# A change to a kernel

A Trainium2 kernel in Tile. Each change is traced through the code before it is run; then its result is given, and at the end why.

## The inputs

From the reference program:

~~~python
D_MODEL = 1024
BATCH = 1
SEQ = 1024
DEPTH = 1
HEAD_DIM = 64
FOX_HEADS = 8
NSA_HEADS = 8
NSA_KV_GROUPS = 2
NSA_REP = NSA_HEADS // NSA_KV_GROUPS
CMP_BLOCK = 32
CMP_STRIDE = 16
CMP_HIDDEN = 256
SLC_BLOCK = 64
SLC_TOPK = 16
WINDOW = 512
Q_BLOCK = 128
REL_BUCKETS = 32
REL_MAX_DIST = 128
D_FF = 4 * D_MODEL
RMS_EPS = 1e-6
NEG_INF = -1e30
FORCED_SCORE = 1e4
SCALE = HEAD_DIM ** -0.5
FOX_W = FOX_HEADS * HEAD_DIM
NSA_W = NSA_HEADS * HEAD_DIM
KV_W = NSA_KV_GROUPS * HEAD_DIM
IN_SPLITS = (FOX_W, FOX_W, FOX_W, FOX_HEADS,
             NSA_W, KV_W, KV_W, KV_W, KV_W, KV_W, KV_W, 3 * NSA_HEADS,
             D_MODEL, D_MODEL)
IN_WIDTH = sum(IN_SPLITS)
kernel_name = "hybrid_fox_nsa_gated_block"
_drawn_inputs = setup_inputs
def setup_inputs(seed: int = 0) -> dict:
    key = jax.random.key(seed)
    ks = jax.random.split(key, 20)
    def w(k, shape, fan_in):
        return jax.random.normal(k, shape, jnp.float32) * fan_in ** -0.5
    def gain(k, shape):
        return 1.0 + 0.05 * jax.random.normal(k, shape, jnp.float32)
    nrm = lambda k, shape: jax.random.normal(k, shape, jnp.float32)
    L = DEPTH
    return {
        "x": nrm(ks[0], (BATCH, SEQ, D_MODEL)),
        "rel_bias_table": 0.5 * nrm(ks[1], (REL_BUCKETS, NSA_HEADS)),
        "g_attn": gain(ks[2], (L, D_MODEL)),
        "w_in": w(ks[3], (L, D_MODEL, IN_WIDTH), D_MODEL),
        "b_forget": 3.0 + 0.5 * nrm(ks[4], (L, FOX_HEADS)),
        "cmp_pe_k": 0.5 * nrm(ks[5], (L, CMP_BLOCK, HEAD_DIM)),
        "cmp_w1_k": w(ks[6], (L, CMP_BLOCK * HEAD_DIM, CMP_HIDDEN), CMP_BLOCK * HEAD_DIM),
        "cmp_w2_k": w(ks[7], (L, CMP_HIDDEN, HEAD_DIM), CMP_HIDDEN),
        "cmp_pe_v": 0.5 * nrm(ks[8], (L, CMP_BLOCK, HEAD_DIM)),
        "cmp_w1_v": w(ks[9], (L, CMP_BLOCK * HEAD_DIM, CMP_HIDDEN), CMP_BLOCK * HEAD_DIM),
        "cmp_w2_v": w(ks[10], (L, CMP_HIDDEN, HEAD_DIM), CMP_HIDDEN),
        "w_br_fox": w(ks[11], (L, FOX_W, D_MODEL), FOX_W),
        "w_br_nsa": w(ks[12], (L, NSA_W, D_MODEL), NSA_W),
        "w_out": w(ks[13], (L, D_MODEL, D_MODEL), D_MODEL),
        "g_mlp": gain(ks[14], (L, D_MODEL)),
        "w_ff1": w(ks[15], (L, D_MODEL, D_FF), D_MODEL),
        "w_ff2": w(ks[16], (L, D_FF, D_MODEL), D_FF),
        "g_final": gain(ks[17], (D_MODEL,)),
    }
def setup_inputs(seed=0):
    import zlib
    import numpy as np
    out = dict(_drawn_inputs(seed))
    spreads = {}
    factors = {'g_attn': 3.498, 'cmp_pe_k': 7.772}
    for name, (base, spread) in spreads.items():
        noise = np.random.default_rng([zlib.crc32(name.encode()), seed]).standard_normal(out[name].shape)
        drawn = base * np.exp(spread * noise) if base else spread * noise
        out[name] = __import__('jax').numpy.asarray(drawn.astype(out[name].dtype))
    for name, factor in factors.items():
        out[name] = (out[name] * factor).astype(out[name].dtype)
    return out
~~~

## The kernel

This version passes the check below. Parts that the changes do not touch are left out, as marked.

~~~python
import math
from contextlib import ExitStack, nullcontext
import numpy as np
import concourse.bass as bass
import concourse.tile as tile
from concourse import mybir
from concourse.masks import make_identity
F32 = mybir.dt.float32
FR = mybir.dt.float32r
BF = mybir.dt.bfloat16
AF = mybir.ActivationFunctionType
OP = mybir.AluOpType
PSUM = bass.MemoryType.PSUM
DRAM = bass.MemoryType.DRAM
P = 128
T = 1024
D = 1024
NT = 8
H = 512
HD = 64
NH = 8
# ... lines 22 to 28 left out
HUGE = 3.0e38
O_FQ, O_FK, O_FV, O_FL = 0, 512, 1024, 1536
O_NQ, O_KC, O_VC, O_KS, O_VS, O_KW, O_VW = 1544, 2056, 2184, 2312, 2440, 2568, 2696
O_NG, O_GA, O_GB = 2824, 2848, 3872
# ... lines 33 to 49 left out
class Steps:
    def __init__(self):
        self.steps, self.late, self.ws = [], [], []
    def add(self, cost, fn, w=None):
        if w is not None:
            self.ws.append((len(self.steps), w))
        self.steps.append((cost, fn))
        if cost:
            for e in self.late:
                e[0] -= cost
            while self.late and self.late[0][0] <= 0:
                _, c, f, w = self.late.pop(0)
                self.add(c, f, w)
    def after(self, wait, cost, fn, w=None):
# ... lines 64 to 68 left out
    def flush(self):
        while self.late:
            _, c, f, w = self.late.pop(0)
            self.add(c, f, w)
def interleave(a, b, lead=1.0):
    ta = sum(c for c, _ in a) or 1
    tb = sum(c for c, _ in b) or 1
    out, i, j, ca, cb = [], 0, 0, 0, 0
    while i < len(a) or j < len(b):
# ... lines 78 to 86 left out
def run(steps):
    for _, f in steps:
# ... lines 89 to 91 left out
class Kernel:
    def __init__(self, ctx, tc, a, out):
        self.ctx, self.tc, self.nc, self.a, self.out = ctx, tc, tc.nc, a, out
        self.w_in = a["w_in"]
        self.wq, self.seq, self.wpos, self.wloaded, self.wdone = [], [], {}, [], []
    def pools(self):
        tc, ctx = self.tc, self.ctx
        self.cp = ctx.enter_context(tc.tile_pool(name="const", bufs=1))
        self.small = ctx.enter_context(tc.tile_pool(name="small", bufs=2))
        self.dp = ctx.enter_context(tc.tile_pool(name="dram", bufs=1, space=DRAM))
        self.ps = ctx.enter_context(tc.tile_pool(name="ps", bufs=1, space=PSUM))
        self.wp = ctx.enter_context(tc.tile_pool(name="wp", bufs=2))
        self.big = ctx.enter_context(tc.tile_pool(name="big", bufs=4))
        self.accs = self.ps.tile([P, H], F32, tag="A", bufs=1, name="accs")
        self.an = 0
    def psS(self, name):
        return self.ps.tile([P, H], F32, tag="S", bufs=3, name=name)
    def psT(self, name):
# ... lines 110 to 113 left out
    def psP(self, name):
        return self.ps.tile([P, H], F32, tag="Pj", bufs=2, name=name)
    def mm(self, *a, **k):
        self.last = self.nc.tensor.matmul(*a, **k)
    def tr(self, *a, **k):
        self.last = self.nc.tensor.transpose(*a, **k)
    def wadd(self, parts, name, shape=(8, P), pool=None, gates=False, now=False):
        self.wq.append((parts, name, shape, pool, gates))
        if now:
            self.place(len(self.wq) - 1)
        return len(self.wq) - 1
    def place(self, w):
        if w not in self.wpos:
            self.wpos[w] = len(self.seq)
            self.seq.append(w)
    def commit(self, st):
        st.flush()
        for _, w in sorted(st.ws):
# ... lines 132 to 138 stand in the diff
            for sl, src in parts:
                self.nc.sync.dma_start(raw if sl is None else raw[:, :, sl], src)
            self.wloaded.append(raw)
    def wsplit(self, n):
        nc = self.nc
        while len(self.wdone) <= min(n, len(self.seq) - 1, self.wcap):
            m = len(self.wdone)
            _, name, shape, pool, gates = self.wq[self.seq[m]]
            raw = self.wloaded[m]
            if gates:
                st = self.wgate
                nc.scalar.copy(st[:, :, 0:32], raw)
                nc.vector.tensor_sub(st[:, :, 32:64], raw, st[:, :, 0:32].bitcast(F32))
                self.wdone.append((st, None))
                continue
            p, t, b = (pool() if callable(pool) else pool) or (self.wp, "w", self.SPL)
            th, tl = (t, t) if callable(pool) else (t + "h", t + "l")
            hi = p.tile([P, *shape], FR, tag=th, bufs=b, name=f"wh_{name}")
            lo = p.tile([P, *shape], FR, tag=tl, bufs=b, name=f"wl_{name}")
            nc.scalar.copy(hi, raw)
            nc.vector.tensor_sub(lo, raw, hi.bitcast(F32))
            self.wdone.append((hi, lo))
# ... lines 161 to 166 stand in the diff
        self.wload(n + 1)
        self.wsplit(n)
        self.wload(n + self.RAW)
        self.wsplit(n + 1)
        self.wload(n + 1 + self.RAW)
        return self.wdone[n]
    def wcols(self, c0, n=P):
        return self.w_in[:, c0:c0 + n].rearrange("(k p) c -> p k c", p=P)
    def idents(self):
        nc, cp = self.nc, self.cp
        self.idn = cp.tile([P, P], F32, name="idn")
        make_identity(nc, self.idn)
        self.zero = cp.tile([P, P], F32, name="zero")
        nc.gpsimd.memset(self.zero, 0.0)
    def consts(self):
        nc, cp, a, tmp = self.nc, self.cp, self.a, self.att
        self.idb = cp.tile([P, P], BF, name="idb")
        nc.vector.tensor_copy(self.idb, self.idn)
        m = tmp.tile([P, 256], F32, tag="ot", bufs=3, name="cmask")[:, 0:P]
        nc.gpsimd.memset(m, 0.0)
        nc.gpsimd.affine_select(out=m, in_=m, compare_op=OP.is_ge, fill=BIG, base=0,
# ... lines 188 to 192 left out
        nc.gpsimd.affine_select(out=self.rv, in_=self.rv, compare_op=OP.is_ge, fill=0.0, base=-31,
                                pattern=[[0, 1]], channel_multiplier=1)
        rows = tmp.tile([32, P], F32, tag="ot", bufs=3, name="rows")
# ... lines 196 to 203 left out
    def rstd(self, xt, junk, name):
# ... lines 205 to 208 left out
        nc.scalar.activation(s, ss, AF.Sqrt, scale=1.0 / D, bias=self.eps)
        v = sp.tile([P, 1], F32, tag="v", name="v_" + name)
        nc.vector.tensor_scalar(v, ss, 1.0 / D, EPS, op0=OP.mult, op1=OP.add)
        return self.newton(s, v, name)
    def newton(self, s, v, name):
# ... lines 214 to 217 left out
        nc.vector.scalar_tensor_tensor(t, y, v, y, OP.mult, OP.mult)
        nc.vector.tensor_scalar(t, t, -0.5, 1.5, op0=OP.mult, op1=OP.add)
# ... lines 220 to 222 left out
    def big_tile(self, name, dtype=FR):
        return self.big.tile([P, 8, H], dtype, tag="big", name=name)
    def norm(self, x, y, g, junk, name):
        r = self.rstd(x, junk, name)
        for c in range(2):
            cs = slice(c * H, c * H + H)
            self.normed = self.nc.vector.scalar_tensor_tensor(y[c], x[:, cs], r, g[c], OP.mult, OP.mult).ins
    def turn_tile(self, y, half, j, name, psf=None):
        nc = self.nc
        hi, lo = self.hT[half]
        def one(c):
            pt = (psf or self.psT)(f"tn_{name}_{c}")
# ... lines 235 to 237 left out
            dh, dl = (t[:, 4 * c:4 * c + 4, j * P:(j + 1) * P] for t in (hi, lo))
            self.turned = [nc.scalar.copy(dh, pv).ins,
                           nc.vector.tensor_sub(dl, pv, dh.bitcast(F32)).ins]
        return [(4 * TR, lambda c=c: one(c)) for c in range(2)]
    def proj(self, st, n, half, name, done, psf=None, parts=1):
# ... lines 243 to 245 left out
        def part(q, i):
            hi, lo = self.wget(n)
            if q == 0 and i == 0:
                box["ps"] = (psf or self.psP)(f"{name}_{half}")
            c = slice(q * w_, q * w_ + w_)
            hh, hl = self.hT[half]
            mm = [(w, h, k) for w, h in ((lo, hh), (hi, hl), (hi, hh)) for k in range(8)]
            for m in range(4 * i, 4 * i + 4):
                w, h, k = mm[m]
                self.mm(box["ps"][:, c], w[:, k, :], h[:, k, c], start=m == 0, stop=m == 23)
            if q == parts - 1 and i == 5:
                done(box["ps"])
# ... lines 258 to 261 left out
    def proj_half(self, st, n, half, name, done, psf=None):
# ... lines 263 to 266 left out
    def phase_a(self, qs):
        nc, tc, x, fp = self.nc, self.tc, self.a["x"], self.att
        self.hT = [(self.big_tile(f"hTh{h}"), self.big_tile(f"hTl{h}")) for h in range(2)]
# ... lines 270 to 283 left out
        for _ in range(self.WARM):
# ... lines 285 to 291 left out
        self.wgate = self.wp.tile([P, 8, P], FR, tag="wh", bufs=self.SPL, name="wh_g")
# ... lines 293 to 301 left out
        def tile_(i, y):
            return self.turn_tile(y, i // 4, i % 4, f"a{i}", None if i else self.psS)
        def split(steps, at):
            tot, c, k, out = sum(c for c, _ in steps), 0.0, 0, [[]]
            for e in steps:
                if k < len(at) and c >= at[k] * tot:
                    k += 1
                    out.append([])
                out[-1].append(e)
                c += e[0]
            return out
# ... lines 313 to 339 left out
    def gates(self, st):
# ... lines 341 to 344 left out
        def mats(half, q, nq):
            w, _ = self.wget(n)
# ... lines 347 to 425 left out
        for half in range(2):
            st[2].after(st[2].wait() + self.BACK * (1 - half), 4 * 60, lambda half=half: ahead(back, half))
    BACK = 7000
    def rel_tables(self):
        nc, fp, a = self.nc, self.att, self.a
        tmp = fp.tile([P, T], F32, tag="P1", bufs=2, name="reltmp")
# ... lines 432 to 443 left out
        u = fp.tile([8, 2048], F32, tag="V", bufs=2, name="u")
# ... lines 445 to 464 left out
    def q_pair(self, st, c0, name, out, bufs, psf=None):
        nc = self.nc
        n = self.wadd([(None, self.wcols(c0))], name)
        def done(half, ps):
            if half == 0:
                out["q"] = [self.att.tile([P, T], FR, tag="Q", bufs=bufs, name=f"Q{name}_{j}") for j in range(2)]
            c = slice(half * H, half * H + H)
            for j, q in enumerate(out["q"]):
                own = slice(64 * j, 64 * j + 64)
                oth = slice(64 - 64 * j, 128 - 64 * j)
                nc.scalar.activation(q[own, c], ps[own], AF.Copy, scale=-SCALE)
                nc.vector.scalar_tensor_tensor(q[oth, c], ps[own], -SCALE, q[own, c].bitcast(F32),
                                               OP.mult, OP.subtract)
        for half in range(2):
            self.proj_half(st, n, half, name, lambda ps, half=half: done(half, ps), psf)
    def k_pair(self, st, parts, name, alloc, late=None):
# ... lines 481 to 483 left out
        def done(half, ps):
            if half == 0:
                box["k"] = alloc()
            c = slice(half * H, half * H + H)
            for j, (kk, ll) in enumerate(box["k"]):
                own = slice(64 * j, 64 * j + 64)
                oth = slice(64 - 64 * j, 128 - 64 * j)
                nc.scalar.copy(kk[own, c], ps[own])
                nc.scalar.copy(kk[oth, c], ps[own])
                nc.vector.tensor_sub(ll[own, c], ps[own], kk[own, c].bitcast(F32))
                nc.gpsimd.tensor_scalar(ll[oth, c], ll[own, c].bitcast(F32), 1.0, 1.0, op0=OP.mult, op1=OP.mult)
        for half in range(2):
# ... lines 496 to 502 left out
    def v_pair(self, st, parts, name, out, bufs, psf=None, pool=None):
# ... lines 504 to 506 left out
        def done(half, ps):
            if half == 0:
                out["v"] = self.att.tile([P, NT, 2, P], FR, tag="V", bufs=bufs, name=f"V{name}")
            vt = self.att.tile([P, H], F32, tag="vt", bufs=self.VT, name=f"vt{name}{half}")
            nc.scalar.copy(vt, ps)
            box[half] = vt
        def turn(half):
# ... lines 514 to 518 left out
            dst = out["v"][:, half * 4:half * 4 + 4]
            nc.scalar.copy(dst[:, :, :, 0:HD], pv)
            nc.vector.tensor_sub(dst[:, :, :, HD:P], pv, dst[:, :, :, 0:HD].bitcast(F32))
        for half in range(2):
# ... lines 523 to 527 left out
    def compress(self, st, c0, w1, w2, pecol, name, last):
# ... lines 529 to 533 left out
        def done(half, ps):
            if half == 0:
                box["eb"] = self.att.tile([P, 2, T], F32, tag="K", bufs=4, name=f"e_{name}")
                box["e"] = box["eb"][:, 0].rearrange("p (g m) -> p g m", g=2)
            pv = ps.rearrange("p (m s) -> p m s", s=2)
            for g in range(2):
                for s in range(2):
                    nc.scalar.copy(box["e"][64 * s:64 * s + 64, g, half * 256:half * 256 + 256],
                                   pv[64 * g:64 * g + 64, :, s])
        def blocks(th):
            raw = box["eb"][:, 1, 0:1008].rearrange("p (t c) -> p t c", t=8)
            for g in range(2):
                src = box["e"][:, g, :]
                nc.vector.tensor_tensor(
                    raw[:, :, g * NC:(g + 1) * NC],
                    ap(src, 8 * th, [src.ap[0], [1, 8], [8, NC]]),
                    self.cols[:, pecol + 8 * th:pecol + 8 * th + 8].unsqueeze(2).to_broadcast([P, 8, NC]), OP.add)
            kt = self.att.tile([P, 2, 8, P], FR, tag="K", bufs=4, name=f"bs_{name}{th}")
            nc.scalar.copy(kt[:, 0, :, 0:126], raw)
            nc.vector.tensor_sub(kt[:, 1, :, 0:126], raw, kt[:, 0, :, 0:126].bitcast(F32))
            box["b", th] = kt
        def mats(r):
            if r == 0:
                box["ph"] = self.psP(f"{name}h")
            bh, bl = box["b", r // 2][:, 0], box["b", r // 2][:, 1]
            wh, wl = self.wget(ns[r])
            i = 0
            for x, w in ((bl, wh), (bh, wl), (bh, wh)):
                for t in range(4):
                    self.mm(box["ph"][0:126, 0:256], x[:, r % 2 * 4 + t, 0:126], w[:, t, :],
# ... lines 564 to 567 left out
            if r == 3:
                sg = self.att.tile([126, 256], F32, tag="c1", bufs=3, name=f"sg_{name}")
                ph = box["ph"][0:126, 0:256]
                nc.scalar.activation(sg, ph, AF.Tanh, scale=0.5)
                nc.vector.tensor_scalar(sg, sg, 0.5, 0.5, op0=OP.mult, op1=OP.add)
                nc.vector.tensor_mul(sg, ph, sg)
                box["sg"] = sg
        def turn():
            pt = self.psP(f"hT_{name}")
# ... lines 577 to 585 left out
        for half in range(2):
            self.proj_half(st, n, half, name, lambda ps, half=half: done(half, ps))
# ... lines 588 to 592 left out
        s1.after(s1.wait() + self.CW[1], 8 * 60, lambda: last(*box["hw"]))
    def compress_kv(self, st, between):
        nc, a, cp = self.nc, self.a, self.cp
        self.kcmp = cp.tile([P, 2, 2, CPAD], FR, name="kcmp")
        self.vcmp = cp.tile([P, 2, P], FR, name="vcmp")
# ... lines 598 to 601 left out
        st[0].add(0, clear)
        def keys(hid, w2s):
            pk = self.psP("kcT")
            for k in range(2):
                self.mm(pk[:, 0:126], w2s[:, k].rearrange("p r d -> p (r d)"), hid[:, k, :],
                                 start=k == 0, stop=k == 1)
            pv = pk[:, 0:126].rearrange("p (g c) -> p g c", g=2)
            nc.scalar.copy(self.kcmp[:, :, 0, 0:NC], pv)
            nc.vector.tensor_sub(self.kcmp[:, :, 1, 0:NC], pv, self.kcmp[:, :, 0, 0:NC].bitcast(F32))
        def values(hid, w2s):
            for g in range(2):
                pw = self.psP(f"vcm{g}")
                for k in range(2):
                    self.mm(pw[0:NC, 0:HD], hid[:, k, g * NC:(g + 1) * NC], w2s[:, k, 0, :],
                                     start=k == 0, stop=k == 1)
                nc.scalar.copy(self.vcmp[0:NC, g, 0:HD], pw[0:NC, 0:HD])
                nc.vector.tensor_sub(self.vcmp[0:NC, g, HD:P], pw[0:NC, 0:HD],
                                     self.vcmp[0:NC, g, 0:HD].bitcast(F32))
                nc.gpsimd.tensor_scalar(self.vcmp[CPAD:P, g], self.vcmp[0:CPAD, g].bitcast(F32), 1.0, 1.0,
                                        op0=OP.mult, op1=OP.mult)
        self.compress(st, O_KC, a["cmp_w1_k"], a["cmp_w2_k"], 0, "kc", keys)
        between()
        self.compress(st, O_VC, a["cmp_w1_v"], a["cmp_w2_v"], 16, "vc", values)
        between()
    def branch_gate(self, st, c0, f, dst):
        nc = self.nc
        n = self.wadd([(None, self.wcols(c0 + f * P))], f"g{c0}_{f}")
        def done(half, ps):
            s = self.att.tile([P, H], F32, tag="vt", bufs=self.VT, name=f"sg{c0}_{f}{half}")
            nc.scalar.activation(s, ps, AF.Tanh, scale=0.5)
            nc.gpsimd.tensor_scalar(s, s, 0.5, 0.5, op0=OP.mult, op1=OP.add)
# ... lines 633 to 638 stand in the diff
        out, c = [], 0
        for j in range(k):
            e = n if j == k - 1 else c + min(H, -(-(n - c) // (k - j) // 64) * 64)
            out.append((c, e))
            c = e
        return out
    def scores(self, steps, qf, kf, i, off, spans, name, done, diag=False):
        nc = self.nc
        n = spans[-1][1]
        mins = {}
        pcs = self.pieces(n)
        def piece(pj):
            c, e = pcs[pj]
            q = qf()[:, i * P:(i + 1) * P]
            kk, ll = kf()
            ps = self.psS(f"s{name}_{pj}")
            last = diag and e == n
            self.mm(ps[:, 0:e - c], q, ll[:, off + c:off + e], start=True, stop=False)
            self.mm(ps[:, 0:e - c], q, kk[:, off + c:off + e], start=False, stop=not last)
            if last:
                self.mm(ps[:, e - c - P:e - c], self.idb, self.maskb, start=False, stop=True)
            for si, (s0, s1, grp, bias, dst) in enumerate(spans):
                lo, hi = max(s0, c), min(s1, e)
                if lo >= hi:
                    continue
                m = self.small.tile([P, 1], F32, tag="m", bufs=12, name=f"m{name}_{pj}{si}")
                nc.vector.tensor_tensor_reduce(
                    out=dst()[:, lo - s0:hi - s0], in0=ps[:, lo - c:hi - c], in1=bias()[:, lo - s0:hi - s0],
                    scale=1.0, scalar=mins.get(grp, HUGE), op0=OP.add, op1=OP.min, accum_out=m)
                mins[grp] = m
            if pj == len(pcs) - 1:
                done(mins)
        for pj, (c, e) in enumerate(pcs):
            steps.append((2 * max(e - c, 256) / 2.4, lambda pj=pj: piece(pj)))
    def softmax(self, p, nm, name, gate=None):
        nc, sp = self.nc, self.small
        den = sp.tile([P, 1], F32, tag="den", bufs=8, name=f"den{name}")
        nc.scalar.activation(p, p, AF.Exp, bias=nm, scale=-1.0, accum_out=den)
        r = sp.tile([P, 1], F32, tag="rd", bufs=8, name=f"rd{name}")
        nc.vector.reciprocal(r, den)
        nc.gpsimd.tensor_scalar(p, p, r, 1.0 if gate is None else gate, op0=OP.mult, op1=OP.mult)
    def turn(self, blocks, dst, name, fold=None):
        nc = self.nc
        pt = self.psT(f"pt{name}")
        for j, b in enumerate(blocks):
            self.tr(pt[:, j * P:(j + 1) * P], b, self.idn)
        n = len(blocks) * P
        th, tl = dst
        if fold is not None:
            up, dn = th[0:HD, fold], th[HD:P, fold]
            nc.scalar.copy(up, pt[0:HD, fold])
            nc.vector.tensor_sub(dn, pt[0:HD, fold], up.bitcast(F32))
            rest = slice(0, fold.start) if fold.start else slice(fold.stop, n)
            if rest.start == rest.stop:
                return
            src, th, tl = pt[:, rest], th[:, rest], tl[:, rest]
        else:
            src = pt[:, 0:n]
        if len(th.shape) == 3:
            src = src.rearrange("p (a b) -> p a b", b=th.shape[2])
        nc.scalar.copy(th, src)
        nc.vector.tensor_sub(tl, src, th.bitcast(F32))
    def finish(self, pa, dst, j, q0, name):
        nc = self.nc
        own = slice(64 * j, 64 * j + 64)
        oth = slice(64 - 64 * j, 128 - 64 * j)
        t = self.att.tile([P, 256], F32, tag="ot", bufs=3, name=f"ot{name}")
        nc.scalar.copy(t[own], pa[oth])
        nc.vector.tensor_add(t[own], pa[own], t[own])
        if dst is not None:
            nc.sync.dma_start(dst[:, q0:q0 + 256], t[own])
            return
        on, c = self.on[q0 // H], slice(q0 % H, q0 % H + 256)
        nc.scalar.copy(on[own, 3, c], t[own])
        nc.vector.tensor_sub(on[own, 7, c], t[own], on[own, 3, c].bitcast(F32))
    def pt_tile(self, name):
        t = self.att.tile([P, 2, H], FR, tag="PT", bufs=3, name=f"PT{name}")
# ... lines 716 to 720 left out
    def pv(self, chunks, acc_name, done):
# ... lines 722 to 751 left out
    def fox_unit(self, h, g, qf, kf, vf):
# ... lines 753 to 761 left out
        for x, i in enumerate((2 * g, 2 * g + 1)):
            n = P * (i + 1)
            nm = f"f{h}_{i}"
            def dst(x=x, nm=nm):
# ... lines 766 to 788 left out
        dst = self.of_d[h * HD:(h + 1) * HD, :]
# ... lines 790 to 800 left out
    def nsa_unit(self, h, g, qf, ksf, kwf, vf):
# ... lines 802 to 852 left out
        pairs = [(lambda t=t: vs(t), lambda t=t: [sb(0, t), sb(1, t)]) for t in range(0, a + 1)]
# ... lines 854 to 890 left out
        dst = self.on_d[h * HD:(h + 1) * HD, :] if h < NH - 1 else None
# ... lines 892 to 895 left out
    def order(self, h):
        return self.gorder4 if h == 4 else self.gorder
    LAT = 2000.0
    def attend(self, units, feed, holds=(), calls={}):
        cum = [0.0]
        for c, _ in feed:
# ... lines 902 to 909 left out
        def rate():
            done, lo, hi = cum[self.fed], 0.0, 1e9
            for t, kind, c in bounds:
                slope = (c - done) / max(t - self.att_ns, 500.0)
                if kind == 0 and c > done:
                    if slope > hi:
                        return hi
                    lo = max(lo, slope)
                elif kind == 1 and c >= done and t > self.att_ns:
                    if slope < lo:
                        return lo
                    hi = min(hi, slope)
            return lo
# ... lines 923 to 925 left out
        def one():
            self.owed -= cum[self.fed + 1] - cum[self.fed]
            self.fed += 1
            while len(trail) > 1 and trail[1][0] <= self.att_ns - self.SLACK:
                trail.pop(0)
            if trail and trail[0][0] <= self.att_ns - self.SLACK:
                with self.tc.issue_after(trail[0][1]):
# ... lines 933 to 935 left out
        def emit(steps):
            for c, f in steps:
# ... lines 938 to 940 left out
                if c:
                    trail.append((self.att_ns, self.last.ins))
                self.owed += c * rate()
                while free() and self.owed >= 0.5 * (cum[self.fed + 1] - cum[self.fed]):
                    one()
        prev, mark = [], 0.0
        for self.unit, (s1, s2, k) in enumerate(units + [([], [], len(feed))]):
            while self.fed < k:
# ... lines 949 to 951 left out
            while prev and free() and self.att_ns + cum[self.fed] - mark < (self.LAT if self.unit > 1 else self.LAT1):
                one()
            both = interleave(s1, prev, self.LEAD)
            at = max([i for i, x in enumerate(both) if any(x is y for y in s1)], default=-1) + 1
            emit(both[:at])
            mark = self.att_ns + cum[self.fed]
            emit(both[at:])
# ... lines 959 to 963 left out
    def attention(self):
# ... lines 965 to 969 left out
        def fox_qkv(st, p):
            out = {}
            def alloc():
                kt = [self.att.tile([P, 2, T], FR, tag="K", bufs=4, name=f"Kf{p}_{j}") for j in range(2)]
                out["k"] = [(x[:, 0], x[:, 1]) for x in kt]
                return out["k"]
            psf = self.psS if len(st) == 4 else None
            self.k_pair(st, [(None, self.wcols(O_FK + p * P))], f"fk{p}", alloc)
            self.q_pair(st, O_FQ + p * P, f"fq{p}", out, 4, psf)
            self.v_pair(st, [(None, self.wcols(O_FV + p * P))], f"fv{p}", out, 2, psf,
                        (lambda: (self.att, "PT", 3)) if psf else None)
            return out
        qs4, f1 = [Steps() for _ in range(4)], Steps()
        self.early = {n: lambda: (self.att, "Q", 4) for n in ("fq0", "fv0")}
        self.gates(qs4)
        pairs = [fox_qkv(qs4, 0)]
        for st in qs4:
            self.commit(st)
        gl = [(O_GA, f, self.ga_d) for f in range(8)] + [(O_GB, f, self.gb_d) for f in range(8)]
        dl, holds = [0], []
        for p in range(1, 4):
            holds.append((len(f1.steps), 8 * (p - 1)))
            pairs.append(fox_qkv((f1,), p))
            f1.flush()
            dl.append(len(f1.steps))
# ... lines 995 to 1000 stand in the diff
        def nsa_k(st, g, late=None):
            out = kvs[g]
            def alloc():
                kst = self.att.tile([P, 2, CPAD + T], FR, tag="KS", bufs=1, name=f"ks{g}")
                kwt = self.att.tile([P, 2, T], FR, tag="KW", bufs=1, name=f"kw{g}")
                for x in range(2):
                    nc.gpsimd.tensor_scalar(kst[:, x, 0:CPAD], self.kcmp[:, g, x, :].bitcast(F32), 1.0, 1.0,
                                            op0=OP.mult, op1=OP.mult)
                out["ks"] = (kst[:, 0], kst[:, 1])
                out["kw"] = (kwt[:, 0], kwt[:, 1])
                return [(kst[:, 0, CPAD:], kst[:, 1, CPAD:]), out["kw"]]
            self.k_pair((st,), two(g, O_KS, O_KW), f"nk{g}", alloc, late)
        def nsa_v(st, g):
            self.v_pair((st,), two(g, O_VS, O_VW), f"nv{g}", kvs[g], 2)
        def nsa_q(st, p):
            out = {}
            self.q_pair((st,), O_NQ + p * P, f"nq{p}", out, 4, None if p else self.psS)
# ... lines 1018 to 1025 left out
        while len(gl) > self.NGATE:
            self.branch_gate((f2,), *gl.pop(0))
# ... lines 1028 to 1041 left out
        while len(gl) > 2:
            self.branch_gate((f2,), *gl.pop(0))
        fa, fb = Steps(), Steps()
        while gl:
            self.branch_gate((fa, fb), *gl.pop(0))
# ... lines 1047 to 1050 left out
        f2.add(0, self.load_of)
        base = len(f2.steps)
        f2.ws += [(base + i, w) for i, w in fb.ws]
        f2.steps += fb.steps
        holds2.append((len(f2.steps), 17))
        f2.add(0, lambda: self.load_on((0, 1)))
        due[28] = len(f2.steps)
        base = len(f2.steps)
        self.branch_fox(f2)
        at = base + self.ON2
        f2.ws = [(i + (i >= at), w) for i, w in f2.ws]
        f2.steps.insert(at, (0, lambda: self.load_on((2,))))
        holds2.append((at, 25))
        self.commit(f2)
# ... lines 1065 to 1070 stand in the diff
                u = self.rel_tables()
            for q, st in enumerate(qs4[2:]):
                if q:
                    with tc.issue_after(self.logs):
                        self.rel_table_y(u)
# ... lines 1076 to 1082 stand in the diff
                for g in self.gorder:
# ... lines 1084 to 1089 stand in the diff
            self.wcmp = np_.tile([P, NH, 120], F32, tag="wcmp", bufs=1, name="wcmp")
            for x in range(8):
                nc.sync.dma_start(self.wcmp[16 * x:16 * x + 16],
                                  ap(self.y_d, 7 - x, [[128, 16], [2048, NH], [1, 120]]))
            run(f0.steps)
            units = []
            for h in range(NH):
                o, j, kv = qs[h // 2], h % 2, kvs[h // 4]
                for g in self.order(h):
                    units.append((*self.nsa_unit(h, g, lambda o=o, j=j: o["q"][j], lambda kv=kv: kv["ks"],
                                                 lambda kv=kv: kv["kw"], lambda kv=kv: kv["v"]),
                                  due[4 * h + self.order(h).index(g)]))
            tail, k = 0.0, len(f2.steps)
            while tail < self.LEAVE:
# ... lines 1104 to 1114 left out
    def load_o(self, tiles, src, js, name):
        nc = self.nc
        for j in js:
            r = slice(0, HD if name == "on" and j == 3 else P)
            for half, t in enumerate(tiles):
                raw = self.att.tile([P, H], F32, tag="vt", bufs=self.VT, name=f"or{name}{half}{j}")
                nc.sync.dma_start(raw[r], src[j * P:j * P + r.stop, half * H:(half + 1) * H])
                nc.scalar.copy(t[r, j], raw[r])
                nc.gpsimd.tensor_sub(t[r, 4 + j], raw[r], t[r, j].bitcast(F32))
# ... lines 1124 to 1127 left out
    def branch(self, st, wa, stage, name, of, done, wide=False):
        nc = self.nc
        for f2 in range(4):
            n = self.wadd([(None, wa[:, f2 * 256:f2 * 256 + 256].rearrange("(k p) c -> p k c", p=P))],
                          f"br{name}{f2}", shape=(4, 256))
            for fx in range(2):
                for half in range(2):
                    f = 2 * f2 + fx
                    box = {}
                    def part(i, f=f, fx=fx, half=half, n=n, box=box):
                        hi, lo = self.wget(n)
                        if i == 0:
                            box["sg"] = stage(f, half)
                            psf = self.psS if wide and (2 * f + half) % 5 > 1 else self.psP
                            box["ps"] = psf(f"br{name}{f}{half}")
                        o = of()[half]
                        mm = [(w, k + d) for ks in ((0, 1, 2), (3,)) for w, d in ((lo, 0), (hi, 4), (hi, 0))
                              for k in ks]
                        for m in range(6 * i, 6 * i + 6):
                            w, k = mm[m]
                            self.mm(box["ps"], w[:, k % 4, fx * P:(fx + 1) * P], o[:, k],
                                             start=m == 0, stop=m == 11)
                        if i == 1:
                            done(f, half, box["ps"], box["sg"])
                    for i in range(2):
                        st.add(6 * MM, lambda i=i, part=part: part(i), n)
    def branch_fox(self, st):
        nc = self.nc
        def done(f, half, ps, sg):
            nc.vector.tensor_mul(sg, ps, sg)
            nc.sync.dma_start(self.ga_d[f * P:(f + 1) * P, half * H:(half + 1) * H], sg)
        box = {}
        def stage(f, half):
            if f < self.FST:
                sg = self.att.tile([P, H], F32, tag="vt", bufs=self.VT, name=f"msf{f}{half}")
            else:
                if not box:
                    box["t"] = self.att.tile([P, 4, H], F32, tag="V", bufs=2, name="msf")
# ... lines 1166 to 1168 left out
        self.branch(st, self.a["w_br_fox"], stage, "f", lambda: self.of, done)
    def load_of(self):
        self.of = [self.big_tile(f"of{half}") for half in range(2)]
        self.load_o(self.of, self.of_d, range(4), "of")
    def merge(self):
# ... lines 1174 to 1182 left out
        def done(f, half, ps, sg):
            sg, pf = sg
            nc.vector.tensor_mul(sg, ps, sg)
            nc.vector.tensor_add(sg, sg, pf)
            if mrg[half] is None:
                mrg[half] = (hx_tile(f"mh{half}") if half else self.big_tile("mh0"), hx_tile(f"ml{half}"))
            th, tl = (t[:, f] for t in mrg[half])
            nc.scalar.copy(th, sg)
            nc.vector.tensor_sub(tl, sg, th.bitcast(F32))
# ... lines 1192 to 1216 left out
        def wpart(acc, xx, w, k0, t, first, last):
            hi, lo = self.wget(w)
# ... lines 1219 to 1230 left out
                junk = dest("t1" if th else "b11", j, self.big_tile, whole=True)
# ... lines 1232 to 1236 left out
        def wout(r):
# ... lines 1238 to 1240 left out
            def part(n, i):
                u, ch = blocks[n]
                mine = [x for x in range(8) if blocks[x][1] == ch]
                first, last = n == mine[0], n == mine[-1]
                if first:
                    wide = (i < 2, ch == 1, ch == 0)[r]
                    acc[ch, i] = (self.psS if wide else self.psP)(f"wo{r}{ch}{i}")
                th, j = divmod(i, 4)
                wpart(acc[ch, i], mrg[th], wo[r, u, ch], 2 * u, slice(j * P, j * P + P), first, last)
                if last:
                    x1_done(i, ch, acc[ch, i])
# ... lines 1252 to 1259 left out
        V = self.hv = {}
# ... lines 1261 to 1270 left out
        def split(key, j, src, alloc):
            hi, lo = dest(key, j, alloc)
            nc.scalar.copy(hi, src)
            self.tlast = nc.vector.tensor_sub(lo, src, hi.bitcast(F32)).ins
        def first_half(j, c):
            pv = turned(ys[j], c, f"m{j}")
            hi, lo = dest("b21" if c else "b11", j, self.big_tile)
# ... lines 1278 to 1284 left out
        def second_half(j, c):
            pv = turned(ys[4 + j], c, f"m{4 + j}")
            t1 = q(odd[:, j % 2])
            if c == 0:
                nc.vector.tensor_sub(t1, pv, bf[j][:, 0:4, :])
                split("t1", j, t1, self.big_tile)
                return
            two = xp.tile([P, 2, H], F32, tag="o", name=f"bt_{j}")
            b22, t2 = q(two[:, 0]), q(two[:, 1])
            nc.scalar.copy(b22, pv)
            nc.vector.tensor_sub(t2, b22, t1)
            split("t2", j, t2, self.big_tile)
            nc.vector.tensor_sub(t1, t2, bf[j][:, 0:4, :])
            split("t3", j, t1, hx_tile)
            nc.vector.tensor_sub(t2, bf[j][:, 4:8, :], t2)
            rest.append(lambda: (split("b22", j, b22, hx_tile), split("t4", j, t2, hx_tile)))
# ... lines 1301 to 1325 left out
        done, self.defer = self.defer, None
# ... lines 1327 to 1339 left out
    LEADU = 4
    NU = NFF // 2
    FIRST = (("a11", "b11", "X"), ("a12", "b21", "W"), ("s2", "t2", "X"), ("s1", "t1", "Z"),
             ("s3", "t3", "X"), ("s4", "b22", "Z"), ("a22", "t4", "X"))
    GROUPS = (("a11", "a12"), ("s2", "s1"), ("s3", "s4"), ("a22",))
    GROUP_OF = (0, 0, 1, 1, 2, 2, 3)
    def ff1_prepare(self):
        self.hid_d = self.dp.tile([self.NU, 7, P, H], F32, name="hid_d")
        self.raw1, self.wop, self.uns = {}, {}, {}
# ... lines 1349 to 1358 left out
    def wsplit1(self, u, g):
# ... lines 1360 to 1362 left out
        keys = self.GROUPS[g]
        n = 4 * len(keys)
        if g == 0:
            src = self.raw_half(u, 0)
        elif g == 3:
            src = self.raw_half(u, 1)[:, 4:8]
        else:
            src = self.wsum(u)[g - 1]
        hi = self.wp.tile([P, n, P], FR, tag="wh", bufs=self.SPL, name=f"w1h{u}{g}")
        lo = self.wp.tile([P, n, P], FR, tag="wl", bufs=self.SPL, name=f"w1l{u}{g}")
        nc.scalar.copy(hi, src)
        nc.vector.tensor_sub(lo, src, hi.bitcast(F32))
        self.wop[u, g] = {k: (hi[:, 4 * i:4 * i + 4], lo[:, 4 * i:4 * i + 4]) for i, k in enumerate(keys)}
    def wsum(self, u):
        if u not in self.uns or "sums" not in self.uns[u]:
            e = self.nc.gpsimd if u > 1 else self.nc.vector
            a, b = self.raw_half(u, 0), self.raw_half(u, 1)
            p, q = (self.wp.tile([P, 8, P], F32, tag="wr", bufs=self.RAW, name=f"ss{x}_{u}") for x in range(2))
            with self.tc.issue_after(self.tlast) if u == 1 else nullcontext():
                e.tensor_add(p[:, 4:8], b[:, 0:4], b[:, 4:8])
                e.tensor_sub(p[:, 0:4], p[:, 4:8], a[:, 0:4])
                e.tensor_sub(q[:, 0:4], a[:, 0:4], b[:, 0:4])
                e.tensor_sub(q[:, 4:8], a[:, 4:8], p[:, 0:4])
            self.uns.setdefault(u, {})["sums"] = p, q
        return self.uns[u]["sums"]
    def ff1(self, u, i):
        wk, hk, bank = self.FIRST[i]
        U = self.uns.setdefault(u, {})
        def part(x):
            self.wsplit1(u, self.GROUP_OF[i])
            wh, wl = self.wop[u, self.GROUP_OF[i]][wk]
            h = self.hv[hk]
            fresh = x == 0 and i in (0, 1, 3)
            if fresh:
                alloc = {(2, 1): self.psX, (3, 0): self.psT, (3, 1): self.psT}
                U[bank] = alloc.get((u, i), self.psS if bank == "X" else self.psP)(f"f{bank}{u}{i}")
            w, hh = ((wl, h[:, 0:4]), (wh, h[:, 4:8]), (wh, h[:, 0:4]))[x]
            last = x == 2 and i in (1, 5, 6)
            for k in range(4):
                self.mm(U[bank], w[:, k, :], hh[:, k, :], start=fresh and k == 0, stop=last and k == 3,
                        skip_group_check=True)
            if x == 2:
                if self.defer is None:
                    self.ff1_done(u, i)
                else:
                    self.defer[u, i] = lambda: self.ff1_done(u, i)
# ... lines 1409 to 1412 left out
    def ff1_done(self, u, i):
        nc, fp, U = self.nc, self.o4, self.uns[u]
        def hq(n):
            both = ("h11", "h21"), ("h22", "s1"), ("s2", "s4"), ("s3", "h12")
            x, y = next(x for x in both if n in x)
            for v, w in both if u == self.NU - 1 else ((x, y),):
                if v + w not in U:
                    U[v + w] = fp.tile([P, 2, H], F32, tag="o", name=f"{v}{w}_{u}")
# ... lines 1421 to 1424 left out
        def act(c, src=None):
            nc.scalar.activation(c, c if src is None else src, AF.Relu)
            nc.scalar.activation(c, c, AF.Square)
        def add(n, bank):
            self.added = nc.vector.tensor_add(U[n], U[bank], U[n]).ins
            act(U[n])
# ... lines 1431 to 1454 left out
    def hidden(self):
        order = [(u, i) for u in range(self.LEADU) for i in range(2, 7)]
        order += [(u, i) for u in range(self.LEADU, self.NU) for i in range(7)]
        need = [(u, self.GROUP_OF[i]) for u, i in order]
        gs = [g for n, g in enumerate(need) if n == 0 or need[n - 1] != g]
        for n, (u, i) in enumerate(order):
            at = gs.index(need[n])
# ... lines 1462 to 1468 left out
    SECOND = (("h11", "w11", "X", (0, 0)), ("s1", "t1", "Z", (1, 1)), ("s2", "t2", "X", (0, 1)),
              ("s3", "t3", "X", (1, 1)), ("h22", "t4", "X", (1, 0)), ("s4", "w22", "Z", (0, 1)),
              ("h12", "w21", "W", (0, 0)))
    G = 4
    def output(self):
# ... lines 1474 to 1477 left out
        W, ops, banks, box = {}, {}, {}, {"n": 0}
        def quadrant(c, k):
            x, y = int(k[1]) - 1, int(k[2]) - 1
            src = a["w_ff2"][c * G * 256:(c + 1) * G * 256, y * H:(y + 1) * H]
# ... lines 1482 to 1506 left out
        def operand(name, parts):
# ... lines 1508 to 1510 left out
            for q in range(G // 2):
                s = slice(2 * q, 2 * q + 2)
                src = parts(q)
# ... lines 1514 to 1533 left out
        def product(n):
            c, i = todo[n]
            so, to = ops.pop(n)
            _, _, bank, (th, ch) = self.SECOND[i]
            mine, other = (two, one) if c % 2 else (one, two)
            sets = other if bank == "Z" else mine
            end = c == nch - 1
            for j in range(4):
                t = slice(j * P, j * P + P)
                fresh = i in (0, 1, 6)
                if fresh:
                    banks[bank, j] = sets[j](f"o{bank}{c}{j}")
                very = end and i == 6 and j == 3
                for c0, c1 in ((0, 256), (256, H)) if very else ((0, H),):
                    ps = banks[bank, j] if c0 == 0 else self.psT("olast")
                    ps = ps[:, 0:c1 - c0]
                    m = 0
                    for x, y in ((1, 0), (0, 1), (0, 0)):
                        for u in range(G):
                            self.mm(ps, so[:, x, u, t], to[:, y, u, c0:c1], start=fresh and m == 0,
                                    stop=i in (4, 5, 6) and m == 3 * G - 1, skip_group_check=True)
                            m += 1
                    x = self.x1[4 * th + j]
                    cs = slice(ch * H + c0, ch * H + c1)
                    with self.tc.high_priority(offset=self.PRIO if very else 0):
                        nc.vector.tensor_add(x[:, cs], ps, x[:, cs])
                        if very:
                            tail(x, cs)
                if end and i == 5 and j == 3:
                    tail(self.x1[3], slice(H, D))
                elif end and i == 4:
                    self.last_norm(4 + j)
                elif end and i == 6 and not very:
                    self.last_norm(j)
# ... lines 1568 to 1595 left out
            x = self.wp.tile([P, D], F32, tag=tag, bufs=self.RAW if tag == "wr" else self.SPL, name=f"x2_{i}")
# ... lines 1597 to 1662 left out
~~~

## The check

Each version is built for the chip and then run in the instruction-level simulator with its race detector on. The run must end, and the outputs must be finite and agree with the reference within bounds. A version can fail by a data race, a semaphore race, a deadlock, NaN or inf, wrong values, a read of memory that it has not written, or a refusal by the build. The simulator fills memory that was never written with NaN and refuses most reads of bytes that still belong to an earlier tile. Tile gives a tile its slot at its first write; tiles of one tag take their slots in the order in which the code first writes them, while other ready work may be reordered; a deadlock over slots is found when the kernel is built.

## Change 1, to the kernel above

~~~diff
--- before.py
+++ after.py
@@ -132,7 +132,7 @@
             self.place(w)
         return st.steps
     def wload(self, n):
-        while len(self.wloaded) <= min(n, len(self.seq) - 1):
+        while len(self.wloaded) <= min(n, len(self.seq) - 1, self.lcap):
             parts, name, shape, _, gates = self.wq[self.seq[len(self.wloaded)]]
             p, t, b = self.early.get(name, lambda: (self.wp, "wr", self.RAW))()
             raw = p.tile([P, 8, 32] if gates else [P, *shape], F32, tag=t, bufs=b, name=f"wr_{name}")
@@ -161,6 +161,7 @@
     RAW, SPL = 2, 3
     early = {}
     wcap = 3
+    lcap = 1 << 30
     VT, VTN = 2, 3
     def wget(self, w):
         n = self.wpos[w]
@@ -633,6 +634,145 @@
             nc.sync.dma_start(dst[f * P:(f + 1) * P, half * H:(half + 1) * H], s)
         for half in range(2):
             self.proj(st[half % len(st)], n, half, f"g{c0}_{f}", lambda ps, half=half: done(half, ps))
+    SEVEN = 5
+    LEADG = 3
+    def gate_seven(self, gp, pairs):
+        nc, tc = self.nc, self.tc
+        NP = len(pairs)
+        raw, wop, sums, banks, outs = {}, {}, {}, {}, {}
+        (h0, l0), (h1, l1) = self.hT
+        V = {"b11": (h0[:, 0:4], l0[:, 0:4]), "b21": (h0[:, 4:8], l0[:, 4:8]), "b22": (h1[:, 4:8], l1[:, 4:8])}
+        four = lambda n: gp.tile([P, 2, H], F32, tag="b", bufs=5, name=n)
+        def raw_tile(u, x):
+            if u < NP and (u, x) not in raw:
+                c0, f, _ = pairs[u][x]
+                if u + x == 0:
+                    t = self.wp.tile([P, 8, P], F32, tag="wr", bufs=self.RAW, name=f"wr7_{u}{x}")
+                else:
+                    t = gp.tile([P, 8, P], F32, tag="r", bufs=5, name=f"wr7_{u}{x}")
+                nc.sync.dma_start(t, self.wcols(c0 + f * P))
+                raw[u, x] = t
+            return raw.get((u, x))
+        def wsum(u):
+            if u not in sums:
+                a, b = raw_tile(u, 0), raw_tile(u, 1)
+                p, q = self.wp.tile([P, 8, P], F32, tag="wr", bufs=self.RAW, name=f"s7_{u}"), a
+                e = nc.gpsimd
+                e.tensor_add(p[:, 4:8], b[:, 0:4], b[:, 4:8])
+                e.tensor_sub(p[:, 0:4], p[:, 4:8], a[:, 0:4])
+                e.tensor_sub(q[:, 0:4], a[:, 0:4], b[:, 0:4])
+                e.tensor_sub(q[:, 4:8], a[:, 4:8], p[:, 0:4])
+                sums[u] = p, q
+            return sums[u]
+        def wsplit(u, g):
+            if (u, g) in wop:
+                return
+            keys = self.GROUPS[g]
+            n = 4 * len(keys)
+            src = raw_tile(u, 0) if g == 0 else raw_tile(u, 1)[:, 4:8] if g == 3 else wsum(u)[g - 1]
+            hi = self.wp.tile([P, n, P], FR, tag="wh", bufs=self.SPL, name=f"w7h{u}{g}")
+            lo = self.wp.tile([P, n, P], FR, tag="wl", bufs=self.SPL, name=f"w7l{u}{g}")
+            nc.scalar.copy(hi, src)
+            nc.vector.tensor_sub(lo, src, hi.bitcast(F32))
+            wop[u, g] = {k: (hi[:, 4 * i:4 * i + 4], lo[:, 4 * i:4 * i + 4]) for i, k in enumerate(keys)}
+        def operands():
+            tmp = gp.tile([P, 2, 4, H], F32, tag="t4", name="gtmp")
+            for k in ("t2", "t1", "t3", "t4"):
+                t = gp.tile([P, 8, H], FR, tag=k, name=f"g{k}")
+                V[k] = t[:, 0:4], t[:, 4:8]
+            add, sub = nc.vector.tensor_add, nc.vector.tensor_sub
+            f = lambda t, s: t[:, s].bitcast(F32)
+            def split(k, x, src):
+                hi, lo = (t[:, 2 * x:2 * x + 2] for t in V[k])
+                nc.scalar.copy(hi, src)
+                sub(lo, src, hi.bitcast(F32))
+            B = {}
+            for x in range(2):
+                s, z = slice(2 * x, 2 * x + 2), slice(2 * x + 4, 2 * x + 6)
+                b11, t1 = tmp[:, 0, s], tmp[:, 1, s]
+                t2 = four(f"gt2f{x}")
+                B[x] = b11, t1, t2
+                add(b11, f(h0, s), f(l0, s))
+                add(t1, f(h1, s), f(l1, s))
+                sub(t1, t1, b11)
+                add(t2, f(h1, z), f(l1, z))
+                sub(t2, t2, t1)
+                split("t2", x, t2)
+            for x in range(2):
+                split("t1", x, B[x][1])
+            for x in range(2):
+                b11, t1, t2 = B[x]
+                sub(b11, t2, b11)
+                split("t3", x, b11)
+            for x in range(2):
+                z, t2 = slice(2 * x + 4, 2 * x + 6), B[x][2]
+                sub(t2, f(h0, z), t2)
+                add(t2, t2, f(l0, z))
+                split("t4", x, t2)
+        def done(u, i):
+            U, O = banks[u], outs.setdefault(u, {})
+            def tile_(n):
+                if n not in O:
+                    x, y = next(p for p in (("h11", "h21"), ("h22", "h12")) if n in p)
+                    t = four(f"{x}g{u}")
+                    O[x], O[y] = t[:, 0], t[:, 1]
+                return O[n]
+            def sig(n, src=None):
+                t = tile_(n)
+                nc.scalar.activation(t, t if src is None else src, AF.Tanh, scale=0.5)
+                nc.gpsimd.tensor_scalar(t, t, 0.5, 0.5, op0=OP.mult, op1=OP.add)
+                half, (_, f, dst) = int(n[1]) - 1, pairs[u][int(n[2]) - 1]
+                nc.sync.dma_start(dst[f * P:(f + 1) * P, half * H:(half + 1) * H], t)
+            if i in (0, 2, 3):
+                n, b = {0: ("h11", "X"), 2: ("h21", "X"), 3: ("h22", "Z")}[i]
+                nc.scalar.copy(tile_(n), U[b])
+            elif i < 6:
+                n, b = {1: ("h11", "W"), 4: ("h22", "X"), 5: ("h21", "Z")}[i]
+                nc.vector.tensor_add(O[n], U[b], O[n])
+                sig(n)
+            else:
+                sig("h12", U["X"])
+        def product(u, i):
+            wk, hk, bank = self.FIRST[i]
+            U = banks.setdefault(u, {})
+            fresh = i in (0, 1, 3)
+            def part(x):
+                wsplit(u, self.GROUP_OF[i])
+                wh, wl = wop[u, self.GROUP_OF[i]][wk]
+                hh, hl = V[hk]
+                if fresh and x == 0:
+                    U[bank] = (self.psT if (u, i) == (3, 0) else self.psS if bank == "X" else self.psP)(f"g{bank}{u}{i}")
+                w, h = ((wl, hh), (wh, hl), (wh, hh))[x]
+                for k in range(4):
+                    self.mm(U[bank], w[:, k, :], h[:, k, :], start=fresh and x + k == 0,
+                            stop=x == 2 and k == 3 and i in (1, 5, 6), skip_group_check=True)
+                if x == 2:
+                    done(u, i)
+            return [lambda x=x: part(x) for x in range(3)]
+        for u in range(2):
+            raw_tile(u, 0)
+        order = [(u, i) for u in range(self.LEADG) for i in (0, 1)]
+        order += [(u, i) for u in range(self.LEADG) for i in range(2, 7)]
+        order += [(u, i) for u in range(self.LEADG, NP) for i in range(7)]
+        need = [(u, self.GROUP_OF[i]) for u, i in order]
+        gs = [g for n, g in enumerate(need) if n == 0 or need[n - 1] != g]
+        self.early["nk0"] = lambda: (gp, "r", 5)
+        for n, (u, i) in enumerate(order):
+            at = gs.index(need[n])
+            for v, g in gs[at:at + 2]:
+                wsplit(v, g)
+            for v, g in gs[at:at + 5]:
+                raw_tile(v, 0 if g == 0 else 1)
+            for x, f in enumerate(product(u, i)):
+                with tc.issue_after(self.last.ins) if n > 0 else nullcontext():
+                    f()
+            if n == 0:
+                operands()
+            if n == len(order) - 3:
+                self.lcap = self.wcap = 1 << 30
+                self.wload(self.nfox)
+                self.wsplit(self.nfox)
+                self.wload(self.nfox + 1)
     @staticmethod
     def pieces(n):
         k = -(-n // H)
@@ -995,6 +1135,8 @@
         holds.append((len(f1.steps), 24))
         self.compress_kv((f1,), lambda: self.branch_gate((f1,), *gl.pop(0)))
         self.commit(f1)
+        self.nfox = len(self.seq)
+        pairs7 = [(gl.pop(0), gl.pop(0)) for _ in range(self.SEVEN)]
         f0, f2, kvs, qs = Steps(), Steps(), [{}, {}], []
         two = lambda g, c0, c1: [(slice(0, HD), self.wcols(c0 + g * HD, HD)),
                                  (slice(HD, P), self.wcols(c1 + g * HD, HD))]
@@ -1065,6 +1207,7 @@
         self.commit(f2)
         with tc.tile_pool(name="fox", bufs=2) as fp:
             self.att = fp
+            self.lcap = self.nfox - 1
             self.phase_a([st.steps for st in qs4])
             self.make_diag(fp, 1, (0,))
             with tc.issue_after(self.turned[1]), tc.issue_after(self.last.ins):
@@ -1076,7 +1219,7 @@
                 for n, (_, f) in enumerate(st.steps):
                     with tc.issue_after(self.last.ins) if n else nullcontext():
                         f()
-                self.wcap = 1 << 30
+                self.wcap = self.nfox - 1
             units = []
             for h in range(NH):
                 o, j = pairs[h // 2], h % 2
@@ -1084,6 +1227,8 @@
                     units.append((*self.fox_unit(h, g, lambda o=o, j=j: o["q"][j], lambda o=o, j=j: o["k"][j],
                                                  lambda o=o: o["v"]), dl[h // 2]))
             self.attend(units, f1.steps, holds)
+        with tc.tile_pool(name="seven", bufs=1) as gp:
+            self.gate_seven(gp, pairs7)
         with tc.tile_pool(name="nsa", bufs=2) as np_:
             self.att, self.VT = np_, self.VTN
             self.make_diag(np_, 1, (0, 2))
~~~

### Trace

1. The hunks in order.
- `wload` gains the bound `self.lcap`; class default `1 << 30`.
- New method `gate_seven`: pool tags `r` (5), `b` (5), `t4`, `t2`, `t1`, `t3`; existing `wp` tags `wr` (2), `wh`/`wl` (3); PSUM through `psS`, `psP`, `psT`; writes to `ga_d`/`gb_d`.
- `attention` records `self.nfox` and pops ten gate entries into `pairs7`.
- `lcap` is set to `nfox - 1` before `phase_a`.
- `wcap` becomes `nfox - 1` instead of unlimited.
- A pool `seven` (bufs=1) opens between `fox` and `nsa`, and `gate_seven` runs in it.

2. Do the caps starve a `wget`? In f1 the largest index is `nfox - 1`, since `self.nfox = len(self.seq)` follows `self.commit(f1)`. `wload` fills up to index `nfox - 1`, `wsplit` likewise, so `return self.wdone[n]` exists for every f1 weight. `wsplit` never asks for an unloaded raw, because both caps are equal. Afterwards both become `1 << 30`. No starvation.

3. Gate list count. `gl` starts with 16; `compress_kv` calls `between()` twice, leaving 14. `SEVEN = 5` pops ten: (A2,A3), (A4,A5), (A6,A7), (B0,B1), (B2,B3). Four remain, enough for `while len(gl) > 2` and the `fa, fb` pair. Any use inside lines 1028 to 1041 is left out.

4. Is the seven-product algebra right? S1=`p[4:8]`=a21+a22, S2=`p[0:4]`=S1-a11, S3=`q[0:4]`=a11-a21, S4=`q[4:8]`=a12-S2; `GROUPS` (s2,s1) and (s3,s4) match the order of the halves. `q = a` overwrites `raw(u,0)` in place, but `p` reads a11 first, and the group 0 split always precedes in `gs`.

Operands: t1=b12-b11, t2=b22-t1, t3=t2-b11=b22-b12, t4=b21-t2. The token halves are h0/h1 and the k halves are chunks 0:4 and 4:8, as `V` says.

5. Outputs. i=0 copies X=P1 to h11; i=1 adds W=a12·b21: C11. i=2 makes X=P1+s2·t2, copied to h21. i=3 copies Z=s1·t1 to h22; i=4 adds s3·t3 in X, and h22=X+Z=C22. i=5 adds s4·b22 to Z: h21 = C12. i=6: X plus a22·t4 = C21, as h12. `half = int(n[1]) - 1` is the token half and `int(n[2]) - 1` the feature, so C12 goes to token half 1, feature 0. Correct. Then tanh(x/2), times 0.5 plus 0.5, as `branch_gate` does.

6. PSUM. `start` occurs only at `fresh and x + k == 0`, i in (0,1,3), one group per tile and one tile per bank, so no other group's `first_mm` clears it. The Trainium skill (PSUM) says that the hardware allows a synchronised read of a partial sum in the middle of a group, so the copies of X at i=0 and i=2 are sound on the chip; Tile orders the following matmul after them.

Slots: X00, X10, X20 take the three `S` banks; X0 frees after (0,6). `(3, 0)` uses `psT`. W and Z take two `Pj` slots, and each W is read in its own step. No bank is short.

7. Is the tag `t4` a collision? `gtmp` and `gt4` both use tag `t4` with one slot. `gt4` is first written in `split("t4", 0, t2)`. Every access to `gtmp` (b11, t1) precedes that: the last is `split("t3", 1, b11)`. In the last loop only `h0`, `l0` and `t2`, a `b` tile, are used. The slot is given at first write, not at the `tile()` call, so `gt4` takes over a released slot. Closed by the order of the four loops.

8. Tag `b`, five slots. Order: h11g0, gt2f0, gt2f1, h11g1, h11g2: five. Sixth is h22g0 at (0,3). By then gt2f0 and gt2f1 have their last reads in `operands`, emitted after n=0; slots come from the free pool, so h22g0 gets one although h11g0 lives until (0,5). Later at (1,3): h11g1 and h11g2 are live, and g0's tiles are finished. Fits.

9. Tag `r`, five slots: raw(1,0), raw(2,0), raw(0,1) at n=0; raw(1,1) at n=4; raw(2,1) at (0,6), five live at most. raw(3,0) at (1,6): raw(0,1) ended with split (0,3). raw(3,1) at (2,2): raw(1,0) ended with split (1,2). At the end raw(3,x) are finished and raw(4,x) live, so the `nk0` load has a slot.

10. Tag `wr`, two slots: raw(0,0), then p0 at n=4; p1 at (0,6), when p0 ended with split (0,1) and raw(0,0) with split (0,2). p2 to p4 follow one at a time; then `wload(nfox + 1)` takes one. All f1 raws were already split.

Tag `wh`/`wl`, three slots: (0,0),(1,0),(2,0) at n=2; (0,1) at n=4 waits only for the matmuls of u=0, earlier in code. At n=len-3, i.e. (4,4): (4,2), (4,3) and the new split make three, with (4,1) consumed. Every release depends on earlier code, so no cycle.

11. `issue_after(self.last.ins)` adds edges only on TensorE, in code order; `operands` sits after n=0 and feeds (0,2) onward. (0,1) uses b21 from `hT`. No backward edge.

12. Does the `nk0` raw outlive its pool? `wload(nfox)` puts it in `gp` if it is the first f0 weight; `wsplit(nfox)` reads it before the pool closes. Which weight leads f0 lies in lines left out.

13. Who holds `hT`? Four `big` slots, four tiles; the next `big_tile` is in `load_of`, a step of f2, after this point. f0 reads `hT` too. Still intact.

14. Engines: GpSimd touches only SBUF tiles; scalar and vector read PSUM as fp32; `tensor_add(O[n], U[b], O[n])` has one PSUM input. The gate stores reach `ga_d` before `branch_fox` by Tile's tracking. Legal.

15. Space. `seven`: r 20, b 20, four 16 KiB tags 64, total 104 KiB. `big` 64 and `wp` 32 (8 plus 24) make 200 KiB; const and small must fit in what is left of about 208 KiB. The printed const tiles (idn, zero, idb, kcmp, vcmp) are about 3 to 4 KiB, others are left out, so the sum cannot be formed. The printed fox tags K 32, Q 16, V 16, PT 12, P1 8, vt 4, ot 3, c1 3 come to 94 KiB with more unseen, so 104 is of a like size.

16. Precision: operands are rebuilt as hi+lo in fp32 and split again into hi and lo, with three products as before; the sums lose a bit or two. The gate passes through a sigmoid. Bounds should hold.

17. Weighing: no race, cycle or wrong index found. The riskiest new access is `gt4` on `gtmp`'s slot, closed by the t3 loop preceding the t4 loop. The remaining doubt is space in step 15. A pass is expected.

Verdict before the run: it passes the check (chance of passing: 74 in 100).

### Result

The version passed the check.

## Why change 1 passed

A near version deadlocked:

~~~text
DeadlockException: Deadlock detected!
Tile wr7_21_4288 (needed by I-4289, InstDMACopy from kernel.py::653) is waiting for a slot of tag 'r' of pool 'seven' (bufs=4); all of that tag's slots are held by wr7_01_4022, wr7_11_4176, wr7_20_4018, wr7_30_4020.
Tile s70_0_4166 (needed by I-4168, InstTensorTensor from kernel.py::661) is waiting for a slot of tag 'wr' of pool 'wp' (bufs=2); all of that tag's slots are held by wr7_00_4006, wr7_10_4008.
If the tiles on a line above must be live at the same time, raise bufs= for their tag or give some of them another tag.
  line 1804, in kernel: with tile.TileContext(nc, schedule_with_timeline_sim=True) as tc:
~~~

From that version to this one (the hunks that bear on the fault; 5 others are left out):

~~~diff
--- before.py
+++ after.py
@@ -643,12 +643,12 @@
         (h0, l0), (h1, l1) = self.hT
         V = {"b11": (h0[:, 0:4], l0[:, 0:4]), "b21": (h0[:, 4:8], l0[:, 4:8]), "b22": (h1[:, 4:8], l1[:, 4:8])}
-        four = lambda n: gp.tile([P, 2, H], F32, tag="b", bufs=6, name=n)
+        four = lambda n: gp.tile([P, 2, H], F32, tag="b", bufs=5, name=n)
         def raw_tile(u, x):
             if u < NP and (u, x) not in raw:
                 c0, f, _ = pairs[u][x]
-                if x == 0 and u < 2:
+                if u + x == 0:
                     t = self.wp.tile([P, 8, P], F32, tag="wr", bufs=self.RAW, name=f"wr7_{u}{x}")
                 else:
-                    t = gp.tile([P, 8, P], F32, tag="r", bufs=4, name=f"wr7_{u}{x}")
+                    t = gp.tile([P, 8, P], F32, tag="r", bufs=5, name=f"wr7_{u}{x}")
                 nc.sync.dma_start(t, self.wcols(c0 + f * P))
                 raw[u, x] = t
@@ -657,5 +657,5 @@
             if u not in sums:
                 a, b = raw_tile(u, 0), raw_tile(u, 1)
-                p, q = (self.wp.tile([P, 8, P], F32, tag="wr", bufs=self.RAW, name=f"s7{x}_{u}") for x in range(2))
+                p, q = self.wp.tile([P, 8, P], F32, tag="wr", bufs=self.RAW, name=f"s7_{u}"), a
                 e = nc.gpsimd
                 e.tensor_add(p[:, 4:8], b[:, 0:4], b[:, 4:8])
~~~

The weak spot is tag `wr` of pool `wp`, with two slots. In the passing version `if u + x == 0:` puts only raw(0,0) there. `p, q = self.wp.tile(...), a` then asks for one new tile and writes `q` over raw(u,0), so p0 takes the second slot while raw(0,0) is still being read. p1 is first written at (0,6), after splits (0,1) and (0,2) have read p0 and q0, which is raw(0,0).

The near version had `if x == 0 and u < 2:`, so raw(0,0) and raw(1,0) filled both slots, and it took `p` and `q` both from `wr`. I-4168, waiting with `s70_0`, comes from line 661, which the second hunk's line numbers make the first `e.tensor_add(p[:, 4:8], ...)`. The message names `wr7_00` and `wr7_10` as the holders. The first is still read by the subtractions that follow this add, the second by the later `wsum(1)`. Neither can be released before the write that waits.

`wr7_21` on tag `r` is likely downstream: its holder `wr7_01` ends only after split (0,3), which comes after that sum.

The rule that fits the message and the stated slot behaviour: a slot is freed only after its tile's last access, read or write. The new version avoids it with two edits that are both needed: raw(1,0) moves to tag `r`, and `q` is written in place over raw(u,0), whose old contents nothing reads after these subtractions. No program was built from the near version, so nothing reached a chip.

The trace in hindsight. The forecast was right. Step 10 decided it, counting raw(0,0) and p0 in two `wr` slots; steps 4 and 9 support it, with the in-place `q = a` and five `r` tiles.

Step 2's "because both caps are equal" holds for f1 but not throughout: `wcap` is 3 through `phase_a` and becomes `nfox - 1` only afterwards. What is needed throughout is that `wcap` is not above `lcap`, with `wget` calling `wload` before `wsplit`; the old `1 << 30` would have let `wsplit(n + 1)` ask for an unloaded raw at the last f1 weight. Step 9 is false in "raw(1,0), raw(2,0), raw(0,1) at n=0": raw(1,0) is requested earlier, by `for u in range(2)`; the five still stand.

Step 15's open space total and step 16's hoped-for precision are settled by the pass. Step 12 rested on left-out lines, as did parts of steps 3, 13 and 15.

To carry over. When a change computes sums of loaded tiles into slots of the same tag, count that tag's live tiles at the sum's first write, including inputs still to be read. Check whether an output reuses an input in place.
